# A change to a kernel

A Trainium2 kernel in raw Bass. Each change is traced through the code before it is run; then its result is given, and at the end why.

## The inputs

From the reference program:

~~~python
D_MODEL = 1024
BATCH = 1
SEQ = 1024
DEPTH = 1
RET_HEADS = 4
RET_DK = 128
RET_DV = 256
RET_CHUNK = 128
NSA_HEADS = 8
NSA_KV_GROUPS = 2
NSA_GROUP_HEADS = NSA_HEADS // NSA_KV_GROUPS
NSA_DK = 64
CMP_BLOCK = 32
CMP_STRIDE = 16
CMP_HIDDEN = 256
SEL_BLOCK = 64
SEL_TOPK = 8
WINDOW = 512
D_FF = 2816
CONV_W = 3
EPS = 1e-6
NEG = -1e30
FORCE = 1e9
IN_SIZES = (RET_HEADS * RET_DK, RET_HEADS * RET_DK, RET_HEADS * RET_DV, RET_HEADS * RET_DV,
            NSA_HEADS * NSA_DK,
            NSA_KV_GROUPS * NSA_DK, NSA_KV_GROUPS * NSA_DK, NSA_KV_GROUPS * NSA_DK,
            NSA_KV_GROUPS * NSA_DK, NSA_KV_GROUPS * NSA_DK, NSA_KV_GROUPS * NSA_DK,
            3 * NSA_HEADS, D_MODEL, D_MODEL)
N_IN = sum(IN_SIZES)
_first_inputs = first_inputs
_narrow_inputs = first_inputs
D_MIX = D_MODEL
D_RWKV = D_MIX // 2
D_S5 = D_MIX - D_RWKV
RWKV_HEAD = 64
N_RWKV_HEADS = D_RWKV // RWKV_HEAD
LORA_W = 64
LORA_A = 64
LORA_G = 128
S5_CH = 16
S5_STATE = 64
def setup_inputs(seed=0):
    out = dict(first_inputs(seed))
    for name, value in second_inputs(seed + 1).items():
        if name != "x":
            out[name + "_2"] = value
    return out
def setup_inputs(seed=0):
    import zlib
    import numpy as np
    out = dict(_drawn_inputs(seed))
    spreads = {}
    factors = {'cmp_b1_v': 3.581,
     'b_ada_2': 8.0,
     'rw_w2_2': 8.0,
     'rw_a0_2': 8.0,
     'rw_a2_2': 4.957,
     'rw_k_k_2': 23.07,
     'rw_k_a_2': 7.902,
     'rw_lnx_w_2': 32.166,
     'rw_lnx_b_2': 200.0,
     's5_a_re_2': 64.0,
     's5_a_im_2': 64.0,
     's5_log_dt_2': 64.0,
     's5_b_re_2': 64.0,
     's5_b_im_2': 64.0,
     's5_c_re_2': 64.0,
     's5_c_im_2': 64.0,
     's5_b_glu_2': 28.746,
     's5_gain_2': 24.631}
    for name, (base, spread) in spreads.items():
        noise = np.random.default_rng([zlib.crc32(name.encode()), seed]).standard_normal(out[name].shape)
        drawn = base * np.exp(spread * noise) if base else spread * noise
        out[name] = __import__('jax').numpy.asarray(drawn.astype(out[name].dtype))
    for name, factor in factors.items():
        out[name] = (out[name] * factor).astype(out[name].dtype)
    return out
~~~

## The kernel

This version passes the check below. Parts that the changes do not touch are left out, as marked.

~~~python
from contextlib import ExitStack, contextmanager
import numpy as np
import concourse.bass as bass
from concourse import mybir
P = 128
F32 = mybir.dt.float32
F32R = mybir.dt.float32r
ACT = mybir.ActivationFunctionType
ALU = mybir.AluOpType
AX = mybir.AxisListType.X
S = 1024
D = 1024
KD = D // P
# ... lines 14 to 16 left out
FT = 2816 // P
EPS = 1e-6
RQ, RK, RV, RG, NQ = 0, 4, 8, 16, 24
KCR, VCR, KS, VS, KW, VW, GA, GB, GATE = 28, 29, 30, 31, 32, 33, 34, 42, 50
N_PROJ = 51
GATE_COL = 4352
N_GATE = 24
RET_H, RET_DK, RET_DV = 4, 128, 256
NSA_H, NSA_G, NSA_D = 8, 2, 64
# ... lines 26 to 36 left out
NORM_AT = 176
# ... lines 38 to 40 left out
    def at(self, name, kib, shape, dtype=F32):
# ... lines 42 to 65 left out
def repeat(eng, n, body, between=None):
    body(0)
    if between:
        between(eng)
    if n == 2:
        body(1)
    elif n > 2:
        with eng.Fori(1, n) as p:
            body(p)
def pairs(eng, n, body, between=None):
# ... lines 76 to 78 left out
    repeat(eng, n // 2, both_parities, between)
    if n % 2:
        body(n // 2, 0)
def gemm(nc, mem, name, n_units, k_tiles, weight, rhs, epilogue, at, extra="", norm=None, later=None):
    raw = [mem.at(f"{name}_raw{b}", at + 4 * b, [P, KD, P]) for b in range(2)]
    w_hi = [mem.at(f"{name}_whi{b}", at + 8 + 4 * b, [P, KD, P], F32R) for b in range(2)]
# ... lines 85 to 87 left out
    names += RMS_SEMS if norm else ""
    banks = [(n, [P, NH, HALF], F32) for n in ("acc0", "acc1", "tot")[0:3 if norm else 2]]
    hi, lo = rhs
    with phase(nc, names, banks) as (block, s, ps):
        acc = [ps["acc0"], ps["acc1"]]
        if norm:
            norm.programs(block, s, ps["tot"], NORM_AT)
        @block.sync
        def _(sp):
            def load(p, b, shift=0):
                sp.wait_ge(s[f"split_done{b}"], p)
                view = weight(2 * p + b, shift) if later else weight(2 * p + b)
                sp.dma_start(raw[b][:, 0:k_tiles, :], view).then_inc(s[f"weight_loaded{b}"], 16)
            if later is None:
                pairs(sp, n_units, load)
            else:
                start, shift, last_shift = later
                pairs(sp, 2 * start, load)
                with sp.Fori(start, n_units // 2) as p:
# ... lines 107 to 110 left out
        def _(pool):
            def split(p, b):
                pool.wait_ge(s[f"weight_loaded{b}"], 16 * p + 16)
                pool.wait_ge(s[f"products_done{b}"], p)
                pool_high(nc, w_hi[b][:, 0:k_tiles, :], raw[b][:, 0:k_tiles, :], mem.one).then_inc(s[f"hi_done{b}"], 1)
                pool.wait_ge(s[f"hi_done{b}"], p + 1)
                nc.gpsimd.tensor_tensor(w_lo[b][:, 0:k_tiles, :], raw[b][:, 0:k_tiles, :], w_hi[b][:, 0:k_tiles, :],
                                        ALU.subtract).then_inc(s[f"split_done{b}"], 1)
            pairs(pool, n_units, split, norm.pool_part if norm else None)
        @block.tensor
        def _(pe):
            first = [True]
            def products(p, b):
                pe.wait_ge(s[f"split_done{b}"], p + 1)
                pe.wait_ge(s[f"acc_read{b}"], p)
                ready = (lambda k: norm.ready(pe, k)) if norm and first else None
                first.clear()
                three_pass(nc, acc[b], w_hi[b], w_lo[b], hi, lo, k_tiles, ready=ready).then_inc(s[f"products_done{b}"], 1)
            pairs(pe, n_units, products)
        epilogue(block, s, acc, ps)
def pool_high(nc, out, x, one):
    return nc.gpsimd.tensor_tensor(out, x, one.unsqueeze(2).broadcast_to(x.shape), ALU.mult)
def three_pass(nc, acc, w_hi, w_lo, hi, lo, k_tiles, w_cols=slice(0, P), ready=None):
    last = None
    for k in range(k_tiles):
        if ready:
            ready(k)
        for i, (w, x) in enumerate(((w_hi, hi), (w_hi, lo), (w_lo, hi))):
# ... lines 139 to 146 left out
PRM = {}
# ... lines 148 to 153 left out
ADA = 256
# ... lines 155 to 204 left out
            nc.vector.memset(env["ones"][:], 1.0)
            for i in range(NT):
                b = i % 2
                dve.wait_ge(s[f"turned{b}"], i // 2 + 1)
                nc.vector.tensor_copy(xT[:, :, i * P:(i + 1) * P], turn[b][:]).then_inc(s[f"copied{b}"], 1)
            dve.wait_ge(s["rows_turned"], 1)
            nc.vector.tensor_copy(prm[:, 0:PRM_ROWS * P], ps["rowsT"][:].rearrange("p r c -> p (r c)"))
RMS_SEMS = "squared0 squared1 summed total root_done root_turned row_done rstd_done norm_step hi_done lo_done mid_done modulated "
def rms_programs(nc, mem, env, block, s, tot, name, at, tails, act_middle=None):
    xT, ones, ident = env["xT"], env["ones"], env["ident"]
    sq = [mem.at(f"{name}_sq{b}", at + 4 * b, [P, S]) for b in range(2)]
    sums = mem.at(f"{name}_sums", at + 8, [P, S])
    compact = mem.at(f"{name}_compact", at + 12, [P, NT])
    row = mem.at(f"{name}_row", at + 13, [NT, P])
    rstd = tot.rearrange("p h t -> p (h t)")
    mid = [mem.at(f"{name}_mid{b}", at + 16 + 4 * b, [P, S]) for b in range(2)]
    act_tail, dve_tail, pe_tail = tails(rstd, mid)
    @block.scalar
    def _(act):
        for k in range(KD):
            b = k % 2
            if k >= 2:
                act.wait_ge(s["summed"], k - 1)
            nc.scalar.activation(sq[b][:], xT[:, k, :], ACT.Square).then_inc(s[f"squared{b}"], 1)
        if act_middle:
            act_middle(act)
        act.wait_ge(s["norm_step"], 2)
        nc.scalar.activation(compact[:], compact[:], ACT.Sqrt).then_inc(s["root_done"], 1)
        act.wait_ge(s["root_turned"], 1)
        nc.scalar.activation(row[:], tot[0:NT, 1, 0:P], ACT.Copy).then_inc(s["row_done"], 1)
        if act_tail:
            act_tail(act)
    @block.vector
    def _(dve):
        for k in range(KD):
            dve.wait_ge(s[f"squared{k % 2}"], k // 2 + 1)
            if k == 0:
                nc.vector.tensor_copy(sums[:], sq[0][:]).then_inc(s["summed"], 1)
            else:
                dve.wait_ge(s["summed"], k)
                nc.vector.tensor_tensor(sums[:], sums[:], sq[k % 2][:], ALU.add).then_inc(s["summed"], 1)
        dve.wait_ge(s["total"], 1)
        steps = Steps(dve, s["norm_step"])
        steps.link(nc.vector.tensor_scalar(compact[:], tot[:, 0, 0:NT], 1.0 / D, EPS, ALU.mult, ALU.add))
        steps.do(nc.vector.reciprocal(compact[:], compact[:]))
        dve.wait_ge(s["rstd_done"], 1)
        dve_tail(dve)
    @block.tensor
    def _(pe):
        pe.wait_ge(s["summed"], KD)
        for i in range(NT):
            last = nc.tensor.matmul(tot[:, 0, i:i + 1], sums[:, i * P:(i + 1) * P], ones[:, 0:1], start=True, stop=True)
        last.then_inc(s["total"], 1)
        pe.wait_ge(s["root_done"], 1)
        nc.tensor.transpose(tot[0:NT, 1, 0:P], compact[:], ident[:]).then_inc(s["root_turned"], 1)
        pe.wait_ge(s["row_done"], 1)
        for i in range(NT):
            h, c = divmod(i * P, HALF)
            last = nc.tensor.matmul(tot[:, h, c:c + P], ident[0:NT, i:i + 1].broadcast_to([NT, P]), row[:], start=True, stop=True)
        last.then_inc(s["rstd_done"], 1)
        if pe_tail:
            pe_tail(pe)
# ... lines 267 to 273 stand in the diff
        def tails(rstd, mid):
            self.mid = mid
            def act_tail(act):
                for k in range(KD):
                    act.wait_ge(s["mid_done"], k + 1)
                    if scale is not None:
                        nc.scalar.activation(mid[k % 2][:], mid[k % 2][:], ACT.Identity, bias=prm[:, shift + k:shift + k + 1],
                                             scale=prm[:, scale + k:scale + k + 1]).then_inc(s["modulated"], 1)
                        act.wait_ge(s["modulated"], k + 1)
                    nc.scalar.activation(hi[:, k, :], mid[k % 2][:], ACT.Copy).then_inc(s["hi_done"], 1)
            def dve_tail(dve):
                for k in range(KD):
                    if k >= 2:
                        dve.wait_ge(s["lo_done"], k - 1)
                    if gain is None:
                        nc.vector.tensor_tensor(mid[k % 2][:], xT[:, k, :], rstd, ALU.mult).then_inc(s["mid_done"], 1)
                    else:
# ... lines 291 to 297 stand in the diff
            pool.wait_ge(self.s["hi_done"], k + 1)
            nc.gpsimd.tensor_tensor(lo[:, k, :], self.mid[k % 2][:], hi[:, k, :], ALU.subtract).then_inc(self.s["lo_done"], 1)
    def ready(self, pe, k):
        pe.wait_ge(self.s["lo_done"], k + 1)
def norm_out(nc, mem, env, name, gain, out):
    xT, prm, ident = env["xT"], env["prm"], env["ident"]
    rows = [mem.at(f"{name}_rows{b}", 128 + 4 * b, [P, D]) for b in range(2)]
    o = out.rearrange("a (i p) d -> (a i) p d", p=P)
    banks = [("tot", [P, NH, HALF], F32), ("turn0", [P, KD, P], F32), ("turn1", [P, KD, P], F32)]
    with phase(nc, RMS_SEMS + "gained gained_too scaled " + both("rows_copied turned row_stored"), banks) as (block, s, ps):
        turn = [ps["turn0"], ps["turn1"]]
        @block.gpsimd
        def _(pool):
            pool.wait_ge(s["squared0"], KD // 2)
            pool.wait_ge(s["squared1"], KD // 2)
            for k in range(KD // 2):
                nc.gpsimd.tensor_tensor(xT[:, k, :], xT[:, k, :], prm[:, gain + k:gain + k + 1].broadcast_to([P, S]), ALU.mult)\
                    .then_inc(s["gained"], 1)
        def tails(rstd, mid):
            def dve_tail(dve):
                dve.wait_ge(s["gained"], KD // 2)
                dve.wait_ge(s["gained_too"], KD // 2)
                for i in range(NT):
                    c = slice(i * P, (i + 1) * P)
                    nc.vector.tensor_tensor(xT[:, :, c], xT[:, :, c], rstd[:, c].unsqueeze(1).broadcast_to([P, KD, P]), ALU.mult)\
                        .then_inc(s["scaled"], 1)
            def pe_tail(pe):
                for i in range(NT):
                    pe.wait_ge(s["scaled"], i + 1)
                    b = i % 2
                    if i >= 2:
                        pe.wait_ge(s[f"rows_copied{b}"], i // 2)
                    for k in range(KD):
                        last = nc.tensor.transpose(turn[b][:, k, :], xT[:, k, i * P:(i + 1) * P], ident[:])
                    last.then_inc(s[f"turned{b}"], 1)
            def act_tail(act):
                for i in range(NT):
                    b = i % 2
                    act.wait_ge(s[f"turned{b}"], i // 2 + 1)
                    if i >= 2:
                        act.wait_ge(s[f"row_stored{b}"], 16 * (i // 2))
                    nc.scalar.activation(rows[b][:].rearrange("p (k f) -> p k f", k=KD), turn[b][:], ACT.Copy).then_inc(s[f"rows_copied{b}"], 1)
            return act_tail, dve_tail, pe_tail
        def gain_too(act):
            for k in range(KD // 2, KD):
                nc.scalar.activation(xT[:, k, :], xT[:, k, :], ACT.Copy, scale=prm[:, gain + k:gain + k + 1]).then_inc(s["gained_too"], 1)
        rms_programs(nc, mem, env, block, s, ps["tot"], name, 104, tails, gain_too)
        @block.sync
        def _(sp):
            for i in range(NT):
                b = i % 2
                sp.wait_ge(s[f"rows_copied{b}"], i // 2 + 1)
                sp.dma_start(o[i], rows[b][:]).then_inc(s[f"row_stored{b}"], 16)
            for b in range(2):
                sp.wait_ge(s[f"row_stored{b}"], 16 * (NT // 2))
def store_epilogue(nc, mem, name, at, n_units, dst, step=1):
    stage = [mem.at(f"{name}_stage{b}", at + 4 * b, [P, S]) for b in range(2)]
    half = lambda b, h: stage[b][:].rearrange("p (j h m) -> p h m j", h=NH, j=step)[:, h]
    chunks = lambda b, h, acc: acc[b][:, h, :].rearrange("p (m j) -> p m j", j=step)
    def epilogue(block, s, acc, ps):
        @block.scalar
        def _(act):
            def copy(p, b):
                act.wait_ge(s[f"products_done{b}"], p + 1)
                act.wait_ge(s[f"stored{b}"], 16 * p)
                nc.scalar.activation(half(b, 0), chunks(b, 0, acc), ACT.Copy).then_inc(s[f"epilogue_a{b}"], 1)
                act.wait_ge(s[f"epilogue_a{b}"], p + 1)
                act.wait_ge(s[f"acc_read{b}"], p + 1)
                act.dma_start(dst[bass.ds((2 * p + b) * P, P), :], stage[b][:]).then_inc(s[f"stored{b}"], 16)
            pairs(act, n_units, copy)
            act.wait_ge(s["stored0"], 16 * ((n_units + 1) // 2))
            act.wait_ge(s["stored1"], 16 * (n_units // 2))
        @block.vector
        def _(dve):
            def copy(p, b):
                dve.wait_ge(s[f"products_done{b}"], p + 1)
                dve.wait_ge(s[f"stored{b}"], 16 * p)
                dve.wait_ge(s[f"epilogue_a{b}"], p + 1)
                nc.vector.tensor_copy(half(b, 1), chunks(b, 1, acc)).then_inc(s[f"acc_read{b}"], 1)
            pairs(dve, n_units, copy)
    return epilogue
def residual_gemm(nc, mem, env, name, weight, rhs, k_tiles, gate=None):
    xT, prm = env["xT"], env["prm"]
    def epilogue(block, s, acc, ps):
        @block.vector
        def _(dve):
            def add(p, b):
                dve.wait_ge(s[f"products_done{b}"], p + 1)
                u = 2 * p + b
                x = xT[:, bass.ds(u, 1), :].rearrange("p k (h t) -> p (k h) t", h=NH)
                if gate is None:
                    nc.vector.tensor_tensor(x, x, acc[b][:], ALU.add).then_inc(s[f"acc_read{b}"], 1)
                else:
                    nc.vector.scalar_tensor_tensor(out=x, in0=acc[b][:], scalar=prm[:, bass.ds(gate + u, 1)], in1=x,
                                                   op0=ALU.mult, op1=ALU.add).then_inc(s[f"acc_read{b}"], 1)
            pairs(dve, KD, add)
    gemm(nc, mem, name, KD, k_tiles, weight, rhs, epilogue, 104)
def columns(w, k_tiles):
    v = w.rearrange("a (k p) n -> (a p) k n", p=P)
    return lambda u: v[:, :, bass.ds(u * P, P)]
ADA_W = 2 * P
def feed_forward(nc, mem, env, name, up, down, kind, norm, gate=None, ada=None):
    xT, prm, hi, lo = env["xT"], env["prm"], env["hi"], env["lo"]
    C = FT // 2
    at = 104
    raw = [mem.at(f"{name}_raw{b}", at + 4 * b, [P, KD, P]) for b in range(2)]
    w_hi = [mem.at(f"{name}_whi{b}", at + 8 + 4 * b, [P, KD, P], F32R) for b in range(2)]
    w_lo = [mem.at(f"{name}_wlo{b}", at + 16 + 4 * b, [P, KD, P], F32R) for b in range(2)]
    d_raw = mem.at(f"{name}_draw", at + 24, [P, 2, D])
    d_hi = mem.at(f"{name}_dhi", at + 32, [P, 2, D], F32R)
    d_lo = mem.at(f"{name}_dlo", at + 40, [P, 2, D], F32R)
    g_hi = mem.at(f"{name}_ghi", at + 48, [P, 2, S], F32R)
    g_lo = mem.at(f"{name}_glo", at + 56, [P, 2, S], F32R)
    conv = mem.at(f"{name}_conv", at + 64, [P, S])
    act_out = mem.at(f"{name}_act", at + 68, [P, S])
    prod = [mem.at(f"{name}_prod{j}", at + 72 + 4 * j, [P, S]) for j in range(2)]
    names = ("up_loaded0 up_loaded1 up_hi0 up_hi1 up_split0 up_split1 up_done0 up_done1 a_read b_read "
             "down_loaded down_hi down_split down_done0 down_done1 chunk_done down_read0 down_read1 "
             "conv_done activated product_done g_hi_done g_split vector_step ") + RMS_SEMS
    if ada:
        w_ada, ada_parts = ada
        names += both("ada_in ada_done ada_stored") + "c_done ada_step "
        ada_raw = [mem.at(f"{name}_ada_raw{b}", at + 80 + 8 * b, [P, KD, ADA_W]) for b in range(2)]
        ada_part = [mem.at(f"{name}_ada_part{b}", at + 96 + b, [P, ADA_W]) for b in range(2)]
        c_act = mem.at(f"{name}_ada_c", at + 98, [P, KD])
    banks = [(n, [P, NH, HALF], F32) for n in ("up0", "up1", "dn0", "dn1")]
# ... lines 424 to 430 stand in the diff
                    return
                if isinstance(c, int) and c == 1:
                    part(2 + 2 * j, 0, 1 + j)
                    part(3 + 2 * j, 1, 1 + j)
                elif isinstance(c, int) and c == 0:
                    part(j, j, 0)
                else:
                    part(2 * c + (j + 2), j, c + 1)
            return at_tile
        def turns(eng, hidden, down, between=None):
            def turn(c):
                hidden(c, 0)
                down(c - 1)
                hidden(c, 1)
            hidden(0, 0)
            if between:
                between(eng)
            hidden(0, 1)
            turn(1)
            with eng.Fori(2, C) as c:
                turn(c)
            down(C - 1)
        @block.sync
        def _(sp):
            def load_modulation(u, b, n):
                if isinstance(u, int) and u == 0:
                    sp.wait_ge(s["lo_done"], KD)
                if not (isinstance(n, int) and n == 0):
                    sp.wait_ge(s[f"ada_done{b}"], n)
                sp.dma_start(ada_raw[b][:], w_ada[:, :, bass.ds(u * ADA_W, ADA_W)]).then_inc(s[f"ada_in{b}"], 16)
            modulate = modulation(load_modulation)
            def load_up(c, j):
                for i in range(2):
                    sp.wait_ge(s[f"up_split{i}"], 2 * c + j)
                    sp.dma_start(raw[i][:], up(i, 2 * c + j)).then_inc(s[f"up_loaded{i}"], 16)
                if isinstance(c, int) and c == 0:
                    if j == 1:
                        modulate(0, 0)
                        modulate(0, 1)
                else:
                    modulate(c, j)
            def load_down(d):
                sp.wait_ge(s["down_split"], d)
                sp.dma_start(d_raw[:], down(d)).then_inc(s["down_loaded"], 16)
            turns(sp, load_up, load_down)
        @block.gpsimd
# ... lines 477 to 491 stand in the diff
        @block.tensor
        def _(pe):
            first = [True]
            def up_products(c, j):
                for i in range(2):
                    pe.wait_ge(s[f"up_split{i}"], 2 * c + j + 1)
                    pe.wait_ge(s["b_read" if i else "a_read" if kind == "conv" else "activated"], 2 * c + j)
                    ready = (lambda k: norm.ready(pe, k)) if first else None
                    first.clear()
                    three_pass(nc, acc[i], w_hi[i], w_lo[i], hi, lo, KD, ready=ready).then_inc(s[f"up_done{i}"], 1)
            def down_products(d):
                pe.wait_ge(s["down_split"], d + 1)
                pe.wait_ge(s["g_split"], 2 * d + 2)
                for n in range(KD):
                    b = n % 2
                    pe.wait_ge(s[f"down_read{b}"], 4 * d + n // 2)
                    last = three_pass(nc, dn[b], d_hi, d_lo, g_hi, g_lo, 2, slice(n * P, (n + 1) * P))
                    last.then_inc(s[f"down_done{b}"] if n < KD - 1 else s["chunk_done"], 1)
            turns(pe, up_products, down_products)
        @block.vector
        def _(dve):
            def hidden(c, j):
                f = 2 * c + j
                dve.wait_ge(s["up_done0"], f + 1)
                a = acc[0][:].rearrange("p h t -> p (h t)")
                if kind == "conv":
                    steps = Steps(dve, s["vector_step"], f * 2)
                    dve.wait_ge(s["activated"], f)
                    w = [prm[:, bass.ds(f + (PRM["conv_w"] + FT * i), 1)] for i in range(3)]
                    steps.link(nc.vector.tensor_scalar(conv[:], a, w[2], prm[:, bass.ds(f + PRM["conv_b"], 1)], ALU.mult, ALU.add))
                    steps.link(nc.vector.scalar_tensor_tensor(out=conv[:, 1:S], in0=a[:, 0:S - 1], scalar=w[1], in1=conv[:, 1:S],
                                                              op0=ALU.mult, op1=ALU.add))
                    nc.vector.scalar_tensor_tensor(out=conv[:, 2:S], in0=a[:, 0:S - 2], scalar=w[0], in1=conv[:, 2:S],
                                                   op0=ALU.mult, op1=ALU.add).then_inc(s["a_read"], 1)
                dve.wait_ge(s["activated"], f + 1)
                dve.wait_ge(s["up_done1"], f + 1)
                nc.vector.tensor_tensor(prod[j][:].rearrange("p (h t) -> p h t", h=NH), act_out[:].rearrange("p (h t) -> p h t", h=NH),
                                        acc[1][:], ALU.mult).then_inc(s["b_read"], 1)
                if j == 1:
                    split_low(c, 1)
            def split_low(c, j):
                dve.wait_ge(s["g_hi_done"], 2 * c + j + 1)
                nc.vector.tensor_tensor(g_lo[:, j, :], prod[j][:], g_hi[:, j, :], ALU.subtract).then_inc(s["g_split"], 1)
            def add_down(d):
                for n in range(KD):
                    b = n % 2
                    if n < KD - 1:
                        dve.wait_ge(s[f"down_done{b}"], (4 if b == 0 else 3) * d + n // 2 + 1)
                    else:
                        dve.wait_ge(s["chunk_done"], d + 1)
                    x = xT[:, n, :].rearrange("p (h t) -> p h t", h=NH)
                    if gate is None:
                        nc.vector.tensor_tensor(x, x, dn[b][:], ALU.add).then_inc(s[f"down_read{b}"], 1)
                    else:
                        nc.vector.scalar_tensor_tensor(out=x, in0=dn[b][:], scalar=prm[:, gate + n:gate + n + 1], in1=x,
                                                       op0=ALU.mult, op1=ALU.add).then_inc(s[f"down_read{b}"], 1)
            def weigh(u, b, n):
                steps = Steps(dve, s["ada_step"], u * (KD - 1))
                dve.wait_ge(s[f"ada_in{b}"], 16 * n + 16)
                dve.wait_ge(s[f"ada_stored{b}"], 16 * n)
                for k in range(KD):
                    if k == 0:
                        last = nc.vector.tensor_scalar(ada_part[b][:], ada_raw[b][:, 0, :], c_act[:, 0:1], None, ALU.mult)
                    else:
                        last = nc.vector.scalar_tensor_tensor(out=ada_part[b][:], in0=ada_raw[b][:, k, :], scalar=c_act[:, k:k + 1],
                                                              in1=ada_part[b][:], op0=ALU.mult, op1=ALU.add)
                    if k < KD - 1:
                        steps.link(last)
                last.then_inc(s[f"ada_done{b}"], 1)
            modulate = modulation(weigh)
            def turn(c):
                hidden(c, 0)
                add_down(c - 1)
                split_low(c, 0)
                modulate(c, 0)
                hidden(c, 1)
                modulate(c, 1)
            hidden(0, 0)
            split_low(0, 0)
            if ada:
                dve.wait_ge(s["c_done"], 1)
            modulate(0, 0)
            hidden(0, 1)
            modulate(0, 1)
            turn(1)
            with dve.Fori(2, C) as c:
                turn(c)
# ... lines 579 to 586 stand in the diff
                    nc.scalar.activation(act_out[:], conv[:], ACT.Gelu_apprx_tanh).then_inc(s["activated"], 1)
# ... lines 588 to 593 stand in the diff
            def store_modulation(u, b, n):
# ... lines 595 to 617 stand in the diff
    qT = [mem.at(f"ret_q{b}", 104 + 4 * b, [P, S]) for b in range(2)]
    kT = [mem.at(f"ret_k{b}", 112 + 4 * b, [P, S]) for b in range(2)]
    vT = [mem.at(f"ret_v{b}", 120 + 8 * b, [P, 2, S]) for b in range(2)]
    gT = [mem.at(f"ret_g{b}", 136 + 8 * b, [P, 2, S]) for b in range(2)]
    y32 = [mem.at(f"ret_y{b}", 152 + 8 * b, [P, 2, S]) for b in range(2)]
    dmask = mem.at("ret_dmask", 168, [P, RET_H, P])
    xi = mem.at("ret_xi", 170, [P, RET_H, P])
    col = mem.at("ret_col", 172, [P, 2 * RET_H])
    kn = [mem.at(f"ret_kn{q}", 173 + q, [P, P]) for q in range(2)]
    vn = [mem.at(f"ret_vn{q}", 175 + q, [P, RET_DV]) for q in range(2)]
    pT = [mem.at(f"ret_p{q}", 177 + q, [P, P]) for q in range(2)]
    qx = [mem.at(f"ret_qx{q}", 179 + q, [P, P]) for q in range(2)]
    R = [mem.at(f"ret_R{q}", 181 + q, [P, RET_DV]) for q in range(2)]
    on = [mem.at(f"ret_on{q}", 183 + q, [P, RET_DV]) for q in range(2)]
    stats = [mem.at(f"ret_stats{q}", 185 + q, [P, 16]) for q in range(2)]
    zeta = [mem.at(f"ret_zeta{b}", 187 + b * 0.125, [P, 1]) for b in range(2)]
    dec = [mem.at(f"ret_dec{b}", 187.25 + b * 0.125, [P, 1]) for b in range(2)]
    gain = [mem.at(f"ret_gain{b}", 187.5 + b * 0.125, [P, 2]) for b in range(2)]
    dmask_h = [mem.at(f"ret_dmask_h{b}", 188 + b * 0.5, [P, P]) for b in range(2)]
    xi_h = [mem.at(f"ret_xi_h{b}", 189 + b * 0.5, [P, P]) for b in range(2)]
    names = both("head_loaded gates_loaded turned kv_copied scores_masked q_scaled out_done state_done stats_done root_done "
                 "normed y_turned y_gated silu_done head_done high_done") + "consts zeta_done vector_step scalar_step "
    banks = [(f"{n}{q}", [P, HALF], F32) for n in ("turn", "score", "out", "y") for q in range(2)]
    with phase(nc, names, banks) as (block, s, ps):
        turn, score, outp, y = ([ps[f"{n}0"], ps[f"{n}1"]] for n in ("turn", "score", "out", "y"))
        def heads(eng, body):
            pairs(eng, RET_H, body)
        def use(p, b, n):
            return NCH * p + (NCH // 2) * b + n // 2
        @block.sync
        def _(sp):
            sp.dma_start(dmask[:], ins["k_dmask"].rearrange("h m c -> m h c")).then_inc(s["consts"], 16)
            sp.dma_start(xi[:], ins["k_xi"]).then_inc(s["consts"], 16)
            sp.dma_start(col[:], ins["k_retcol"]).then_inc(s["consts"], 16)
            def load(p, b):
                h = 2 * p + b
                sp.wait_ge(s[f"head_done{b}"], p)
                sp.dma_start(qT[b][:], projT[bass.ds((RQ + h) * P, P), :]).then_inc(s[f"head_loaded{b}"], 16)
                sp.dma_start(kT[b][:], projT[bass.ds((RK + h) * P, P), :]).then_inc(s[f"head_loaded{b}"], 16)
                sp.dma_start(vT[b][:], projT[bass.ds((RV + 2 * h) * P, 2 * P), :].rearrange("(e p) t -> p e t", p=P)).then_inc(s[f"head_loaded{b}"], 16)
                sp.dma_start(gT[b][:], projT[bass.ds((RG + 2 * h) * P, 2 * P), :].rearrange("(e p) t -> p e t", p=P)).then_inc(s[f"gates_loaded{b}"], 16)
            heads(sp, load)
        @block.tensor
        def _(pe):
            def stage_a(p, b, n):
                q, m = n % 2, use(p, b, n)
                if n == 0:
                    pe.wait_ge(s[f"head_loaded{b}"], 48 * p + 48)
                c = slice(n * P, (n + 1) * P)
                pe.wait_ge(s[f"kv_copied{q}"], m)
                pe.wait_ge(s[f"scores_masked{q}"], m)
                nc.tensor.transpose(turn[q][:, 0:P], kT[b][:, c], ident[:])
                for e in range(2):
                    nc.tensor.transpose(turn[q][:, (1 + e) * P:(2 + e) * P], vT[b][:, e, c], ident[:])
                nc.tensor.matmul(score[q][:, 0:P], kT[b][:, c], qT[b][:, c], start=True, stop=True).then_inc(s[f"turned{q}"], 1)
            def stage_b(p, b, n):
                q, m = n % 2, use(p, b, n)
                pe.wait_ge(s[f"kv_copied{q}"], m + 1)
                pe.wait_ge(s[f"scores_masked{q}"], m + 1)
                pe.wait_ge(s[f"q_scaled{q}"], m + 1)
                pe.wait_ge(s[f"normed{q}"], m)
                pe.wait_ge(s[f"state_done{q}"], m)
# ... lines 680 to 702 left out
        def _(act):
            act.wait_ge(s["consts"], 48)
            def copies(p, b, n):
# ... lines 706 to 708 left out
                nc.scalar.activation(vn[q][:], turn[q][:, P:3 * P], ACT.Copy).then_inc(s["scalar_step"], 1)
# ... lines 710 to 821 left out
def nsa_prepare(nc, mem, env, N, projT, ins):
# ... lines 823 to 839 left out
    with phase(nc, names, banks) as (block, s, ps):
# ... lines 841 to 845 left out
        def _(act):
# ... lines 847 to 865 left out
            for j in range(2):
# ... lines 867 to 877 left out
                if j == 0:
                    nc.scalar.activation(N["kcT"][0:NSA_D], ps["out_ps"][0:NSA_D], ACT.Copy, scale=scale).then_inc(s["out_copied"], 1)
                else:
                    nc.scalar.activation(N["vc"][:], ps["out_ps"][:], ACT.Copy).then_inc(s["out_copied"], 1)
# ... lines 882 to 962 left out
def nsa_compressed(nc, mem, env, N, projT, selT, ins):
# ... lines 964 to 973 left out
    before = mem.at("cmp_before", 158, [P, N_BLK, N_BLK])
# ... lines 975 to 981 left out
    with phase(nc, names, banks) as (block, s, ps):
        @block.gpsimd
        def _(pool):
            low, raw = slice(0, NSA_D), (N["ksT"], N["kwT"])
            rows = NSA_D + N_KROWS
            steps = Steps(pool, s["pool_step"])
            for g in range(NSA_G):
                for blk, k in ((N["ks_blk"], N["ksT"]), (N["kw_blk"], N["kwT"])):
                    steps.link(nc.gpsimd.tensor_tensor(blk[0:rows, g], k[0:rows, g], mem.one[0:rows].broadcast_to([rows, S]), ALU.mult))
                for j, both_parts in enumerate((N["ks_both"], N["kw_both"])):
                    steps.link(nc.gpsimd.tensor_tensor(both_parts[low, g], raw[j][low, g], mem.one[low].broadcast_to([NSA_D, S]), ALU.mult))
                    steps.link(nc.gpsimd.tensor_tensor(both_parts[NSA_D:P, g], raw[j][low, g], both_parts[low, g], ALU.subtract))
# ... lines 994 to 1004 left out
        def _(pe):
# ... lines 1006 to 1038 left out
            repeat(pe, NT // 2, two_tiles)
        @block.scalar
        def _(act):
            def body(p, b):
# ... lines 1043 to 1046 left out
                nc.scalar.activation(pT[b][:].rearrange("p k t -> p (k t)"), ps[f"pt{b}"][:], ACT.Copy).then_inc(s[f"p_copied{b}"], 1)
                act.wait_ge(s[f"bias_turned{b}"], p + 1)
                act.wait_ge(s[f"bias_stored{b}"], 16 * p)
                nc.scalar.activation(selrow[b][:], ps["bt"][0:NSA_G * N_BLK, b, :], ACT.Copy).then_inc(s[f"bias_copied{b}"], 1)
# ... lines 1051 to 1111 left out
def nsa_attend(nc, mem, env, N, projT, selT, ins):
# ... lines 1113 to 1125 left out
    GROUPS, before = [], []
# ... lines 1127 to 1132 left out
    with phase(nc, names, banks) as (block, s, ps):
# ... lines 1134 to 1144 left out
        def _(pool):
            steps = Steps(pool, s["pool_step"])
            low, blk = slice(0, NSA_D), slice(NSA_D, NSA_D + N_KROWS)
            def split(h):
# ... lines 1149 to 1152 left out
                for half in (slice(0, NSA_D), slice(NSA_D, P)):
                    steps.link(nc.gpsimd.tensor_tensor(q_high[b][half], qh[b][low], mem.one[low].broadcast_to([NSA_D, S]), ALU.mult))
                steps.link(nc.gpsimd.tensor_tensor(q_low[b][blk], qh[b][blk], mem.one[blk].broadcast_to([N_KROWS, S]), ALU.mult))
# ... lines 1156 to 1223 left out
        def _(act):
# ... lines 1225 to 1235 left out
            for j in range(NJ):
                for n in groups_of(j, 0):
                    copy_group(act, n, lambda o, x: nc.scalar.activation(o, x, ACT.Copy))
# ... lines 1239 to 1281 left out
def gated_epilogue(nc, mem, name, gate, store=None, other=None, split=None):
# ... lines 1283 to 1327 left out
def shift_epilogue(nc, mem, env, name, at, n_units, dst, mu):
# ... lines 1329 to 1331 left out
    def epilogue(block, s, acc, ps):
        @block.scalar
        def _(act):
            def body(p, b):
                act.wait_ge(s[f"products_done{b}"], p + 1)
                act.wait_ge(s[f"epilogue_b{b}"], p)
                nc.scalar.activation(st[b][:].rearrange("p (h t) -> p h t", h=NH), acc[b][:], ACT.Copy).then_inc(s[f"acc_read{b}"], 1)
# ... lines 1339 to 1357 left out
def norm_and_modulation(nc, mem, env, ada_parts, gain):
# ... lines 1359 to 1362 left out
    with phase(nc, names, [("ada", [P, n], F32), ("tot", [P, NH, HALF], F32)]) as (block, s, ps):
        def tails(rstd, mid):
# ... lines 1365 to 1380 left out
        rms_programs(nc, mem, env, block, s, ps["tot"], "norm_final", 40, tails)
# ... lines 1382 to 1390 left out
    at, count = {}, {b: 0 for b in RWKV_BANKS}
# ... lines 1392 to 1459 left out
def rwkv(nc, mem, env, zT, xsave, ins):
    prm, ident, hi, lo, xT = env["prm"], env["ident"], env["hi"], env["lo"], env["xT"]
    T, NL = RWKV_TILES, RWKV_LEVELS
    at = rwkv_bank_uses()
# ... lines 1464 to 1502 left out
    with phase(nc, names, banks) as (block, s, ps):
# ... lines 1504 to 1824 left out
        def _(act):
# ... lines 1826 to 1833 left out
            def keys(f):
                act.wait_ge(s["z_in"], 48 * f + 48)
                nc.scalar.activation(kk[:], k[:], ACT.Copy, scale=neg_k[:, f:f + 1]).then_inc(s["keys_raw"], 1)
# ... lines 1837 to 1853 left out
            def row(name, f, x):
                written(act, "X1", name, f)
                nc.scalar.activation(x[:], X[0:16, 1, 0:P], ACT.Copy).then_inc(s["read_X1"], 1)
            def natural(f, g):
                for j in range(2):
                    written(act, f"X{j}", "nat", f, g)
                    nc.scalar.activation(X0[g][:, :, j, 0, :], X[:, j, 0:P].rearrange("p (h d) -> p h d", h=2), ACT.Copy)
                    nc.scalar.activation(nat[g][:, j].rearrange("p i c -> p (i c)"), X[:, j, P:4 * P], ACT.Copy).then_inc(s[f"read_X{j}"], 1)
            def masked_values(f, g):
                b = g % 2
                written(act, f"X{b}", "mv", f, g)
                nc.scalar.activation(X0[g][:, :, :, 1, :], X[:, b, 0:4 * L].rearrange("p (h j d) -> p h j d", h=2, j=2), ACT.Copy).then_inc(s[f"read_X{b}"], 1)
            def inverse_start(f, g):
                b = g % 2
                written(act, f"Q{b}", "start", f, g // 2)
                nc.scalar.activation(QQ[b][:].rearrange("p e x c -> p (e x c)"), QB[:, b, :], ACT.Copy).then_inc(s[f"read_Q{b}"], 1)
            def inverse_step(f, n2, i, b):
                written(act, f"Q{b}", "qq", f, n2, i)
                if i < NL - 1:
                    nc.scalar.activation(QQ[b][:].rearrange("p e x c -> p (e x c)"), QB[:, b, :], ACT.Copy).then_inc(s[f"read_Q{b}"], 1)
                else:
                    nc.scalar.activation(QQ[b][:, 1].rearrange("p x c -> p (x c)"), QB[:, b, 4 * L:8 * L], ACT.Copy).then_inc(s[f"read_Q{b}"], 1)
            def solved(f, n2):
                for b in range(2):
                    written(act, f"P{b}", "xa", f, n2)
                    nc.scalar.activation(XA[b][:].rearrange("p x c -> p (x c)"), PB[:, b, :], ACT.Copy).then_inc(s[f"read_P{b}"], 1)
# ... lines 1880 to 1890 left out
            def high(f):
                for t in range(NH):
                    taken(act, f"W{t}", "gate", f)
                nc.scalar.activation(tile_of(hi, f), Y[f % 2][:], ACT.Copy).then_inc(s["high"], 1)
# ... lines 1895 to 2212 left out
def s5_setup(nc, mem, env, B5, uperm, xsave, ins):
# ... lines 2214 to 2234 left out
    with phase(nc, names, banks) as (block, s, ps):
# ... lines 2236 to 2262 left out
        def _(act):
# ... lines 2264 to 2271 left out
            for gq in range(8):
                b = gq % 2
                act.wait_ge(s[f"turned{b}"], gq // 2 + 1)
                nc.scalar.activation(vin[:, 2 * gq:2 * gq + 2].rearrange("p g r c -> p (g r) c"), ps[f"t{b}"][:], ACT.Copy).then_inc(s[f"vin_copied{b}"], 1)
# ... lines 2276 to 2402 left out
def s5_run(nc, mem, env, B5, yperm):
# ... lines 2404 to 2416 left out
    with phase(nc, names, banks) as (block, s, ps):
# ... lines 2418 to 2443 left out
        def _(act):
            rows = yperm.rearrange("(g o c) j m -> o j c g m", o=2, c=S5_C)
            for h in range(GP // 4):
                for o in range(2):
# ... lines 2448 to 2450 left out
                    nc.scalar.activation(y8[:, o], ps[f"y{o}"][:], ACT.Copy).then_inc(s[f"y_read{o}"], 1)
# ... lines 2452 to 2525 left out
def s5_gate(nc, mem, env, yperm, ins, cat):
# ... lines 2527 to 2532 left out
    with phase(nc, both("y_in done") + "gelu_done high_done low_done", []) as (block, s, ps):
# ... lines 2534 to 2541 left out
        def _(act):
            for k in range(4):
# ... lines 2544 to 2548 left out
                nc.scalar.activation(z_hi[:, k, :], zz[:, k, :], ACT.Copy).then_inc(s["high_done"], 1)
# ... lines 2550 to 2575 left out
    with phase(nc, "step summed total inverse root scaled high", [("tot", [P, NH, HALF], F32)]) as (block, s, ps):
        @block.vector
        def _(dve):
# ... lines 2579 to 2587 left out
            st.link(nc.vector.tensor_scalar(rs[:], ps["tot"][:].rearrange("p h t -> p (h t)"), 1.0 / 512, EPS, ALU.mult, ALU.add))
# ... lines 2589 to 2597 left out
        def _(pe):
            pe.wait_ge(s["summed"], 1)
            for h in range(NH):
                last = nc.tensor.matmul(ps["tot"][:, h, :], ones[:], sums[:, h * HALF:(h + 1) * HALF], start=True, stop=True)
            last.then_inc(s["total"], 1)
        @block.scalar
        def _(act):
            act.wait_ge(s["inverse"], 1)
            nc.scalar.activation(rs[:], rs[:], ACT.Sqrt).then_inc(s["root"], 1)
            for k in range(4):
                act.wait_ge(s["scaled"], k + 1)
                nc.scalar.activation(hi[:, 4 + k, :], zz[:, k, :], ACT.Copy).then_inc(s["high"], 1)
# ... lines 2610 to 2672 left out
def build(nc, ins, out):
    mem = Memory(nc)
    env = dict(
        xT=mem.at("xT", 0, [P, KD, S]),
        prm=mem.at("prm", 32, [P, PRM_COLS]),
        ident=mem.at("ident", 34, [P, P]),
        ones=mem.at("ones", 35, [P, P]),
        hi=mem.at("h_hi", 40, [P, KD, S], F32R),
        lo=mem.at("h_lo", 72, [P, KD, S], F32R),
    )
    mem.one = env["ones"][:, 0:1]
# ... lines 2684 to 2695 left out
    gemm(nc, mem, "proj", N_PROJ, KD, lambda u, shift: w_in[:, :, bass.ds(u * P + shift, P)], h,
         store_epilogue(nc, mem, "proj", 128, N_PROJ, projT), 104,
         norm=SplitNorm(nc, mem, env, "norm_mix", gain=PRM["norm_mix"]), later=(GA // 2, N_GATE, GATE_COL - GATE * P))
# ... lines 2699 to 2701 left out
    N = nsa_buffers(mem)
# ... lines 2703 to 2716 left out
    gemm(nc, mem, "proj2_z", UU, KD, lambda u: w_in2[:, :, bass.ds(u * P, P)], h,
         shift_epilogue(nc, mem, env, "proj2_z", 128, UU, proj2T, PRM["mu_shift_2"]), 104,
         norm=SplitNorm(nc, mem, env, "norm_mix2", scale=ADA + 8, shift=ADA))
# ... lines 2720 to 2740 left out
~~~

## The check

Each version is built for the chip and then run in the instruction-level simulator with its race detector on. The run must end, and the outputs must be finite and agree with the reference within bounds. A version can fail by a data race, a semaphore race, a deadlock, NaN or inf, wrong values, a read of memory that it has not written, or a refusal by the build. The simulator fills memory that was never written with NaN and refuses most reads of bytes that still belong to an earlier tile.

## Change 1, to the kernel above

~~~diff
--- before.py
+++ after.py
@@ -267,7 +267,7 @@
 class SplitNorm:
     def __init__(self, nc, mem, env, name, gain=None, scale=None, shift=None):
         self.nc, self.mem, self.env, self.name, self.gain, self.scale, self.shift = nc, mem, env, name, gain, scale, shift
-    def programs(self, block, s, tot, at):
+    def programs(self, block, s, tot, at, act_middle=None):
         nc, prm, xT, gain, scale, shift = self.nc, self.env["prm"], self.env["xT"], self.gain, self.scale, self.shift
         hi = self.env["hi"]
         self.s = s
@@ -291,7 +291,7 @@
                         nc.vector.scalar_tensor_tensor(out=mid[k % 2][:], in0=xT[:, k, :], scalar=prm[:, gain + k:gain + k + 1],
                                                        in1=rstd, op0=ALU.mult, op1=ALU.mult).then_inc(s["mid_done"], 1)
             return act_tail, dve_tail, None
-        rms_programs(nc, self.mem, self.env, block, s, tot, self.name, at, tails)
+        rms_programs(nc, self.mem, self.env, block, s, tot, self.name, at, tails, act_middle)
     def pool_part(self, pool):
         nc, hi, lo = self.nc, self.env["hi"], self.env["lo"]
         for k in range(KD):
@@ -424,7 +424,11 @@
     with phase(nc, names, banks) as (block, s, ps):
         acc = [ps["up0"], ps["up1"]]
         dn = [ps["dn0"], ps["dn1"]]
-        norm.programs(block, s, dn[1], NORM_AT)
+        def first_high(act):
+            for i in range(2):
+                act.wait_ge(s[f"up_loaded{i}"], 16)
+                nc.scalar.activation(w_hi[i][:], raw[i][:], ACT.Copy).then_inc(s[f"up_hi{i}"], 1)
+        norm.programs(block, s, dn[1], NORM_AT, first_high)
         def modulation(part):
             def at_tile(c, j):
                 if not ada:
@@ -477,15 +481,11 @@
         def _(pool):
             def split_up(c, j):
                 for i in range(2):
-                    pool.wait_ge(s[f"up_loaded{i}"], 32 * c + 16 * (j + 1))
                     pool.wait_ge(s[f"up_done{i}"], 2 * c + j)
-                    pool_high(nc, w_hi[i][:], raw[i][:], mem.one).then_inc(s[f"up_hi{i}"], 1)
                     pool.wait_ge(s[f"up_hi{i}"], 2 * c + j + 1)
                     nc.gpsimd.tensor_tensor(w_lo[i][:], raw[i][:], w_hi[i][:], ALU.subtract).then_inc(s[f"up_split{i}"], 1)
             def split_down(d):
-                pool.wait_ge(s["down_loaded"], 16 * d + 16)
                 pool.wait_ge(s["chunk_done"], d)
-                pool_high(nc, d_hi[:], d_raw[:], mem.one).then_inc(s["down_hi"], 1)
                 pool.wait_ge(s["down_hi"], d + 1)
                 nc.gpsimd.tensor_tensor(d_lo[:], d_raw[:], d_hi[:], ALU.subtract).then_inc(s["down_split"], 1)
             turns(pool, split_up, split_down, norm.pool_part)
@@ -579,8 +579,18 @@
             add_down(C - 1)
         @block.scalar
         def _(act):
-            def hidden(c, j):
+            def high_up(f, i):
+                act.wait_ge(s[f"up_loaded{i}"], 16 * f + 16)
+                act.wait_ge(s[f"up_done{i}"], f)
+                nc.scalar.activation(w_hi[i][:], raw[i][:], ACT.Copy).then_inc(s[f"up_hi{i}"], 1)
+            def high_down(d):
+                act.wait_ge(s["down_loaded"], 16 * d + 16)
+                act.wait_ge(s["chunk_done"], d)
+                nc.scalar.activation(d_hi[:], d_raw[:], ACT.Copy).then_inc(s["down_hi"], 1)
+            def hidden(c, j, more=True):
                 f = 2 * c + j
+                if more:
+                    high_up(f + 1, 0)
                 act.wait_ge(s["b_read"], f)
                 if kind == "conv":
                     act.wait_ge(s["a_read"], f + 1)
@@ -588,6 +598,8 @@
                 else:
                     act.wait_ge(s["up_done0"], f + 1)
                     nc.scalar.activation(act_out[:].rearrange("p (h t) -> p h t", h=NH), acc[0][:], ACT.Silu).then_inc(s["activated"], 1)
+                if more:
+                    high_up(f + 1, 1)
                 act.wait_ge(s["chunk_done"], c)
                 act.wait_ge(s["b_read"], f + 1)
                 nc.scalar.activation(g_hi[:, j, :], prod[j][:], ACT.Copy).then_inc(s["g_hi_done"], 1)
@@ -595,23 +607,30 @@
                 act.wait_ge(s[f"ada_done{b}"], n + 1)
                 act.dma_start(ada_parts[:, bass.ds(u * ADA_W, ADA_W)], ada_part[b][:]).then_inc(s[f"ada_stored{b}"], 16)
             modulate = modulation(store_modulation)
-            def both_tiles(c):
-                for j in range(2):
-                    hidden(c, j)
-                    modulate(c, j)
+            def both_tiles(c, more=True):
+                hidden(c, 0)
+                modulate(c, 0)
+                high_down(c)
+                hidden(c, 1, more)
+                modulate(c, 1)
             if ada:
                 hidden(0, 0)
+                high_down(0)
                 nc.scalar.activation(c_act[:], prm[:, PRM["c_2"]:PRM["c_2"] + KD], ACT.Silu).then_inc(s["c_done"], 1)
                 modulate(0, 0)
                 hidden(0, 1)
                 modulate(0, 1)
                 both_tiles(1)
-                with act.Fori(2, C) as c:
+                with act.Fori(2, C - 1) as c:
                     both_tiles(c)
+                both_tiles(C - 1, False)
                 for b in range(2):
                     act.wait_ge(s[f"ada_stored{b}"], 16 * (6 * D // ADA_W // 2))
             else:
-                repeat(act, C, both_tiles)
+                both_tiles(0)
+                with act.Fori(1, C - 1) as c:
+                    both_tiles(c)
+                both_tiles(C - 1, False)
 def retention(nc, mem, env, projT, ins):
     prm, ident, hi, lo = env["prm"], env["ident"], env["hi"], env["lo"]
     NCH = S // P
~~~

### Trace

1. The diff, in order.
   - `SplitNorm.programs` takes `act_middle` and passes it to `rms_programs`, which calls it on ACT between the squares and the `norm_step` wait.
   - `first_high`, new on ACT: waits `up_loaded{i}` at 16, reads `raw[i]`, writes `w_hi[i]`, increments `up_hi{i}`.
   - `split_up` on Pool loses the `up_loaded` wait and the high copy. `split_down` loses the `down_loaded` wait and the `d_hi` copy.
   - ACT gains `high_up(f, i)` and `high_down(d)`. `hidden` calls `high_up(f + 1, 0)` before its activation and `high_up(f + 1, 1)` after it, unless `more` is false.
   - The ACT loops change. `both_tiles` puts `high_down(c)` between its two tiles, the last chunk is peeled, and the `ada` prologue puts `high_down(0)` between `hidden(0, 0)` and the `c_done` activation.

2. `first_high`: who writes `raw[i]` first? SP's `load_up(0,0)` waits `up_split{i}` at 0, then loads; `up_loaded{i}` reaches 16 only with all data landed. `raw` is at KiB 104 to 111 and `w_hi` at 112 to 119. The norm scratch starts at 176 (`sq` 176 to 183, `sums` 184 to 187, `compact` 188, `row` 189, `mid` 192 to 199), so nothing overlaps. The waits in `first_high` depend on SP only, and SP waits for nothing there. It closes.

3. Is the copy legal on ACT? `nc.scalar.activation(hi[:, k, :], mid[k % 2][:], ACT.Copy)` already writes F32R from F32 in SBUF. The new copies have matching shapes: `[P, KD, P]` for the up weights and `[P, 2, D]` for the down weights. ScalarE reads and writes SBUF. It closes.

4. Does Pool still read `raw[i]` after its load, with its own `up_loaded` wait gone? Pool waits `up_hi{i}` at f+1. That increment is on an ACT copy which itself waited `up_loaded{i}` at 16f+16, so the load is ordered transitively. Old value check: 32c+16(j+1) equals 16(2c+j)+16. Same number.
   Reload of `raw[i]`: `load_up` waits `up_split{i}` at f, whose increment follows ACT's read through `up_hi`. It closes.

5. Is `w_hi[i]` overwritten while PE or Pool reads it? `high_up(f, i)` waits `up_done{i}` at f. The products f-1 that raise it needed `up_split{i}` at f, so Pool's read of the old `w_hi` is also over. Trip f=1: `up_done` is 1. Middle trip f=10: 10. Last f=21: 21. `high_up` runs for f from 1 to 21, since `hidden(10, 0)` does 21 and `hidden(10, 1, False)` does none. With `first_high`, 22 copies per buffer, as Pool expects. It closes.

6. `d_hi`: `high_down(d)` waits `down_loaded` at 16d+16 and `chunk_done` at d. Pool waits `down_hi` at d+1 before reading `d_raw` and `d_hi`. `load_down` waits `down_split` at d, after both readers. No race. C = 11, and `high_down` runs for d = 0 to 10: one per chunk in either branch. The counts agree.

7. Now progress, without `ada`. ACT in `both_tiles(0)`: `hidden(0,0)` does `high_up(1, 0)` and `high_up(1, 1)`, then `high_down(0)` waits `down_loaded` at 16. SP order by `turns`: `load_up(0,0)`, `load_up(0,1)`, `load_up(1,0)`, `load_down(0)`. `load_up(1,0)` waits `up_split{i}` at 2, from Pool's `split_up(0,1)`, which needs `up_hi{i}` at 2 and `up_done{i}` at 1. Both are met before ACT reaches `high_down(0)`.
   Middle trip c=5: `high_down(5)` needs `load_down(5)`, issued after `load_up(6,0)`, which needs `up_split` 12 from Pool's `split_up(5,1)`. That needs `up_hi` 12, given in `hidden(5,0)`, and Pool's preceding `split_down(4)` needs `down_hi` 5, given by `high_down(4)`. Last trip c=10: `load_up(10,1)` waits `up_split` at 21, from `split_up(10,0)`, then `load_down(10)`. No cycle in this branch.

8. Now with `ada`: does the same prologue move? SP's `load_up` ends with `modulate(c, j)` for c not 0. So `load_up(1,0)`, which stands before `load_down(0)` in SP's queue, runs `modulate(1, 0)`. With c an int equal to 1 that is `part(2 + 2 * j, 0, 1 + j)` and `part(3 + 2 * j, 1, 1 + j)`: `load_modulation(2, 0, 1)` and `load_modulation(3, 1, 1)`. The first, with n = 1, executes `sp.wait_ge(s[f"ada_done{b}"], n)`, that is `ada_done0` at 1. `load_down(0)` is issued only after it passes.

9. Who raises `ada_done0` to 1? DVE's `weigh(0, 0, 0)`, through `modulate(0, 0)`. In DVE's program it stands after `if ada: dve.wait_ge(s["c_done"], 1)`. The sole printed increment of `c_done` is ACT's Silu into `c_act`. In the new ACT order: `hidden(0, 0)`, `high_down(0)`, then that Silu. `high_down(0)` begins with `act.wait_ge(s["down_loaded"], 16 * d + 16)`, here 16.
   The cycle: ACT waits for `down_loaded` 16; SP, which would issue that load, waits for `ada_done0` 1; DVE, which would raise it, waits for `c_done` 1; ACT raises that only after `high_down(0)`.

10. Can anything break it? `down_loaded` has one increment, in SP's `load_down`. The queue of ACT is strict FIFO by the Trainium skill's TensorE page, and a wait in an engine's own program holds what follows. Before the change ACT had no `down_loaded` wait; Pool had it, and Pool feeds neither `c_done` nor DVE's tile (0,1) through its down split. So the old order had slack that the new one removes.
    A second edge agrees: `load_modulation(3, 1, 1)` needs `ada_done1` at 1, from DVE's `modulate(0, 1)` after `hidden(0, 1)`, which waits `activated` at 2. ACT's `hidden(0, 1)` also stands behind `high_down(0)`. The stall is therefore not only a matter of the Silu's place.

11. Is the `ada` branch used? The calls of `feed_forward` in `build` are left out. `ada_parts` is consumed by `norm_and_modulation`, and the second layer's norm takes `scale=ADA + 8`; the only printed producer of `ada_parts` is `store_modulation` in this function. That supports a call with `ada` set.

12. Weighing. Steps 2 to 6 find ordered memory accesses and correct counts, so neither a race nor an uninitialised read is expected first. Steps 8 to 10 give a four-link wait cycle met at chunk 0 of the `ada` feed-forward on every schedule. The only reserve is that the call is not printed. The forecast is a hang.

Verdict before the run: it deadlocks (chance of passing: 3 in 100).

### Result

The version deadlocked.

~~~text
DeadlockException: Deadlock detected!
simulate(): machine quiescent with 6 timeline(s) still parked — deadlock:
  Core 0: ACT waits for SP, SP waits for DVE, DVE waits for ACT.
  The program has branches, so an instruction said to be still to come may never run.
  Core 0: ACT is stuck at I-11647 (EventSemaphore, just before kernel.py:589): down_loaded_9960 (Sem110) is 0 and must be >= 16. SP I-10135 (DMACopy, kernel.py:478) would add 16, but comes 2 instructions after I-10131, where SP is stuck; 2 more instructions would add to it.
  Core 0: SP is stuck at I-10131 (DMACopy, kernel.py:464): ada_done0_9989 (Sem139) is 0 and must be >= 1. DVE I-11271 (TensorScalarPtr, kernel.py:556) would add 1, but comes 8 instructions after I-11256, where DVE is stuck; 3 more instructions would add to it.
  Core 0: DVE is stuck at I-11256 (EventSemaphore, just before kernel.py:554): c_done_9993 (Sem143) is 0 and must be >= 1. ACT I-11649 (Activation, kernel.py:619) would add 1, but comes 3 instructions after I-11647, where ACT is stuck.
  Core 0: PE is stuck at I-10496 (EventSemaphore, just before kernel.py:140): up_split0_9954 (Sem104) is 2 and must be >= 3. PL I-10239 (TensorTensor, kernel.py:486) would add 1, but PL is stuck at it; 3 more instructions would add to it.
  Core 0: PL is stuck at I-10239 (TensorTensor, kernel.py:486): up_hi0_9952 (Sem102) is 2 and must be >= 3. ACT I-11654 (Activation, kernel.py:585) would add 1, but comes 6 instructions after I-11647, where ACT is stuck; 5 more instructions would add to it.
~~~

## Trying a fix

Step 9's cycle is the message's: ACT lacks `down_loaded` 16, SP `ada_done0` 1, DVE `c_done` 1. Chunk 1 repeats it: `load_modulation(6, 0, 3)` needs `weigh(4, 0, 2)`, behind `hidden(1, 1)`. Hence `high_down(c)` must follow `hidden(c, 1)` in both the prologue and `both_tiles`.

~~~diff
--- before.py
+++ after.py
@@ -611,14 +611,14 @@
                 hidden(c, 0)
                 modulate(c, 0)
-                high_down(c)
                 hidden(c, 1, more)
                 modulate(c, 1)
+                high_down(c)
             if ada:
                 hidden(0, 0)
-                high_down(0)
                 nc.scalar.activation(c_act[:], prm[:, PRM["c_2"]:PRM["c_2"] + KD], ACT.Silu).then_inc(s["c_done"], 1)
                 modulate(0, 0)
                 hidden(0, 1)
                 modulate(0, 1)
+                high_down(0)
                 both_tiles(1)
                 with act.Fori(2, C - 1) as c:
~~~

ACT now delivers the Silu, both activations and both stores of a chunk before it waits for that chunk's down weights. Its order, up copy 2c+2, down copy c, up copy 2c+3, matches Pool's and SP's. Chunk 10 still gets its one down copy, so there are 11; buffers and waits are unchanged. The remaining risks are another wait cycle at a later chunk or a race that the hang hid; the trace of both branches shows neither. Chance of passing: 90 in 100.

The patched version passed the check.

The pass confirms that the order with both moves ends and gives right outputs in the simulator; the patched version was not run on a chip. The patch cures the fault, though no run tested either move alone, and chunk 1's cycle was never seen. "must follow" is too wide: from chunk 2 on, and without `ada`, the old place closes no cycle. It gives up the down copy's start between tiles there. With `ada`, chunk 1 has four stores and not two, and all four stand before `high_down(1)` in the patch. The try's appeal to a trace of both branches is too wide: the trace above is of the unpatched order, and with `ada` it follows the waits at chunk 0 only. That the later chunks with `ada` end is shown by the run.

## Why change 1 failed

The deciding rule comes from the code: an engine held at a wait cannot reach a later increment in its own program, so what the loading queue still needs must not stand behind that wait. Before the change the down-load wait stood on Pool, which left ACT free to go on. A chip would hang as well: the Trainium skill's page "Debugging Trainium Hangs" lists unsatisfiable semaphore waits as a cause.

The trace in hindsight. The forecast was right, by the real cause. Steps 8 and 9 decided it, and step 10's second edge also holds: moving the Silu alone would not have been enough.

One count is false: step 12's "four-link wait cycle". The cycle has three waits: ACT for SP, SP for DVE, DVE for ACT.

Step 7 traced a middle chunk only for the branch without `ada`; no step tried chunk 1 with `ada`, where the code holds a second cycle. The patched version has neither cycle.

Step 11 rested on calls that are left out; the message settles that the `ada` branch runs. The passing result also agrees with the orderings closed in steps 2 to 6, on the simulator only.

To carry over. When a wait for a load moves to another engine, list everything the loading queue must pass before it issues that load, in the prologue and first chunks as well as a middle trip. Check that none of it depends on work queued behind the moved wait.
